# A change to a kernel

A Trainium2 kernel in Tile. Each change is traced through the code before it is run; then its result is given, and at the end why.

## The inputs

From the reference program:

~~~python
D_MODEL = 2048
BATCH = 1
SEQ = 256
DEPTH = 1
SB_HEADS = 8
SB_HEAD_DIM = 128
SB_WIDTH = SB_HEADS * SB_HEAD_DIM
SB_BLOCK = 128
SSD_D_INNER = 2048
SSD_HEAD_DIM = 64
SSD_HEADS = SSD_D_INNER // SSD_HEAD_DIM
SSD_GROUPS = 8
SSD_HEADS_PER_GROUP = SSD_HEADS // SSD_GROUPS
SSD_STATE = 128
SSD_CONV = 4
SSD_CHUNK = 256
SSD_CONV_CH = SSD_D_INNER + 2 * SSD_GROUPS * SSD_STATE
MEM_LEN = 256
MEM_HEADS = 4
MEM_HEAD_DIM = 256
MEM_WIDTH = MEM_HEADS * MEM_HEAD_DIM
N_BRANCHES = 3
NORM_EPS = 1e-6
IN_SPLITS = (SB_WIDTH, SB_WIDTH, SB_WIDTH, SB_WIDTH,
             SSD_D_INNER, SSD_CONV_CH, SSD_HEADS,
             MEM_WIDTH, MEM_WIDTH,
             N_BRANCHES * D_MODEL)
IN_WIDTH = sum(IN_SPLITS)
kernel_name = 'hybrid_stickbreak_ssd_memory_gated'
_drawn_inputs = setup_inputs
def setup_inputs(seed: int = 0) -> dict:
    key = jax.random.key(seed)
    ks = jax.random.split(key, 20)
    def dense(k, fan_in, fan_out):
        return jax.random.normal(k, (DEPTH, fan_in, fan_out), jnp.float32) * fan_in ** -0.5
    def gain(k, dim):
        return 1.0 + 0.02 * jax.random.normal(k, (DEPTH, dim), jnp.float32)
    dt0 = jnp.exp(jax.random.uniform(ks[8], (DEPTH, SSD_HEADS), jnp.float32,
                                     float(np.log(1e-3)), float(np.log(1e-1))))
    dt_bias = dt0 + jnp.log(-jnp.expm1(-dt0))
    a_log = jnp.log(jax.random.uniform(ks[9], (DEPTH, SSD_HEADS), jnp.float32, 1.0, 16.0))
    return {
        'x': jax.random.normal(ks[0], (BATCH, SEQ, D_MODEL), jnp.float32),
        'mem': jax.random.normal(ks[1], (BATCH, MEM_LEN, D_MODEL), jnp.float32),
        'norm_w': gain(ks[2], D_MODEL),
        'mem_norm_w': gain(ks[3], D_MODEL),
        'w_in': dense(ks[4], D_MODEL, IN_WIDTH),
        'b_gate': 0.01 * jax.random.normal(ks[5], (DEPTH, N_BRANCHES * D_MODEL), jnp.float32),
        'conv_w': jax.random.normal(ks[6], (DEPTH, SSD_CONV, SSD_CONV_CH), jnp.float32) * SSD_CONV ** -0.5,
        'conv_b': 0.01 * jax.random.normal(ks[7], (DEPTH, SSD_CONV_CH), jnp.float32),
        'dt_bias': dt_bias,
        'a_log': a_log,
        'd_skip': 1.0 + 0.1 * jax.random.normal(ks[10], (DEPTH, SSD_HEADS), jnp.float32),
        'ssd_norm_w': gain(ks[11], SSD_D_INNER),
        'w_mem_kv': dense(ks[12], D_MODEL, 2 * MEM_WIDTH),
        'w_branch_sb': dense(ks[13], SB_WIDTH, D_MODEL),
        'w_branch_ssd': dense(ks[14], SSD_D_INNER, D_MODEL),
        'w_branch_mem': dense(ks[15], MEM_WIDTH, D_MODEL),
        'w_out': dense(ks[16], D_MODEL, D_MODEL),
        'final_norm_w': 1.0 + 0.02 * jax.random.normal(ks[17], (D_MODEL,), jnp.float32),
    }
def setup_inputs(seed=0):
    import zlib
    import numpy as np
    out = dict(_drawn_inputs(seed))
    spreads = {}
    factors = {'norm_w': 3.555,
     'mem_norm_w': 8.0,
     'b_gate': 26.698,
     'conv_b': 58.076,
     'ssd_norm_w': 48.512,
     'final_norm_w': 8.01,
     'd_skip': 8.0}
    for name, (base, spread) in spreads.items():
        noise = np.random.default_rng([zlib.crc32(name.encode()), seed]).standard_normal(out[name].shape)
        drawn = base * np.exp(spread * noise) if base else spread * noise
        out[name] = __import__('jax').numpy.asarray(drawn.astype(out[name].dtype))
    for name, factor in factors.items():
        out[name] = (out[name] * factor).astype(out[name].dtype)
    return out
~~~

## The kernel

This version passes the check below. Parts that the changes do not touch are left out, as marked.

~~~python
# ... lines 1 to 4 stand in the diff
import concourse.tile as tile
from concourse import mybir
from concourse.masks import make_identity
from concourse._compat import with_exitstack
F32 = mybir.dt.float32
F32R = mybir.dt.float32r
AF = mybir.ActivationFunctionType
ALU = mybir.AluOpType
AX = mybir.AxisListType
P = 128
D = 2048
T = 256
NKT = D // P
GW = 512
# ... lines 19 to 24 stand in the diff
MEM_HEADS = 4
SSD_GROUPS = 8
SSD_HEADS = 32
C_SBQ, C_SBK, C_SBV, C_SBZ = 0, 1024, 2048, 3072
C_SSDZ, C_XBC, C_DT = 4096, 6144, 10240
C_MEMQ, C_MEMZ, C_GATE = 10272, 11296, 12320
# ... lines 31 to 37 left out
):
    nc = tc.nc
    const = ctx.enter_context(tc.tile_pool(name="const", bufs=1))
    big = ctx.enter_context(tc.tile_pool(name="big", bufs=16))
    stage = ctx.enter_context(tc.tile_pool(name="stage", bufs=3))
    tmp = ctx.enter_context(tc.tile_pool(name="tmp", bufs=2))
    sm = ctx.enter_context(tc.tile_pool(name="sm", bufs=4))
    dram = ctx.enter_context(tc.tile_pool(name="dram", bufs=1, space=bass.MemoryType.DRAM))
    psA = ctx.enter_context(tc.tile_pool(name="psA", bufs=4, space=bass.MemoryType.PSUM))
    psB = ctx.enter_context(tc.tile_pool(name="psB", bufs=4, space=bass.MemoryType.PSUM))
    cnt = [0]
    def nm(s):
        cnt[0] += 1
        return f"{s}_{cnt[0]}"
# ... lines 52 to 60 stand in the diff
        return tmp.tile(shape, F32, tag="tq", name=nm(n), bufs=2)
    def small(shape, n="small"):
# ... lines 63 to 71 stand in the diff
    convw = const.tile([P, 4, 32], F32, name="convw")
    normw, ssdw, convb = vecs[:, 0:16], vecs[:, 16:32], vecs[:, 32:64]
    vrows_m = tb([16, P], "vrows_m")
    nc.scalar.dma_start(vrows_m, mem_norm_w.rearrange("(r c) -> r c", c=P))
    ones = const.tile([P, P], F32, name="ones")
    nc.gpsimd.memset(ones, 1.0)
    ident = const.tile([P, P], F32, name="ident")
    make_identity(nc, ident)
    mhalf = const.tile([P, 2], F32, name="mhalf")
    nc.gpsimd.memset(mhalf, -0.5)
# ... lines 82 to 92 stand in the diff
    lower = const.tile([P, P], F32, name="lower")
    nc.gpsimd.affine_select(out=lower, in_=ones, compare_op=ALU.is_ge, fill=0.0,
                            base=0, pattern=[[1, P]], channel_multiplier=-1)
    smask = const.tile([P, 3, P], F32, name="smask")
    nc.gpsimd.memset(smask, 0.0)
    for i in (0, 2):
        nc.gpsimd.affine_select(out=smask[:, i], in_=smask[:, 1], compare_op=ALU.is_gt,
                                fill=NEG, base=0, pattern=[[1, P]], channel_multiplier=-1)
    dmask = const.tile([P, P], F32, name="dmask")
# ... lines 102 to 104 left out
    dtb, arow, drow = hrow[:, 0], hrow[:, 1], hrow[:, 2]
    rs_mem = const.tile([P, 2], F32, name="rs_mem")
    rs_x = const.tile([P, 2], F32, name="rs_x")
    rbc_m = const.tile([P, T], F32, name="rbc_m")
    rbc_x = const.tile([P, T], F32, name="rbc_x")
    dts = const.tile([P, 2, SSD_HEADS], F32, name="dts")
    nac = const.tile([P, 2, SSD_HEADS], F32, name="nac")
    edge = const.tile([P, 2, SSD_HEADS], F32, name="edge")
    def rsqrt_mean(dst, ss, n, k):
        m = small([P, k], "ms")
        nc.gpsimd.tensor_scalar(m, ss, 1.0 / n, EPS, ALU.mult, ALU.add)
        nc.gpsimd.tensor_tensor(dst, m, mhalf[:, 0:k], ALU.pow)
# ... lines 117 to 127 stand in the diff
            self.lo = [slot([P, 8, T], F32R, n + "l") for _ in range(nk // 8)]
# ... lines 129 to 136 stand in the diff
                next(lane[0])
                return
# ... lines 139 to 158 stand in the diff
            raw = load_chunk(w, c0, GW, k0, kc)
            if before is not None:
                before(k0)
            wh = stage.tile([P, kc, GW], F32R, tag="wh", name=nm("wh"))
            wl = stage.tile([P, kc, GW], F32R, tag="wl", name=nm("wl"))
            split(wh, wl, raw)
            for j in range(kc):
                kt = k0 + j
                lh, ll = lhs.at(kt)
                first, last = kt == 0, kt == nk - 1
                if cols:
                    for b in range(4):
                        a = acc[b // 2][:, (b % 2) * T:(b % 2 + 1) * T]
                        bs = slice(b * P, (b + 1) * P)
                        nc.tensor.matmul(a, wh[:, j, bs], lh, start=first and b % 2 == 0,
                                         stop=False, skip_group_check=True)
                        nc.tensor.matmul(a, wh[:, j, bs], ll, start=False, stop=False,
                                         skip_group_check=True)
                        nc.tensor.matmul(a, wl[:, j, bs], lh, start=False, stop=last,
                                         skip_group_check=True)
                    continue
                for t in range(2):
                    a = acc[t]
                    tt = slice(t * P, (t + 1) * P)
                    nc.tensor.matmul(a, lh[:, tt], wh[:, j], start=first, stop=False)
# ... lines 184 to 194 stand in the diff
                nc.vector.tensor_tensor(dst[:, b0 + 2 * pr:b0 + 2 * pr + 2], acc[pr],
                                        scale.unsqueeze(1).to_broadcast([P, 2, T]), ALU.mult)
# ... lines 197 to 207 stand in the diff
                u = tq([P, 2, T], "u")
                nc.vector.tensor_tensor(u, acc[pr], scale.unsqueeze(1).to_broadcast([P, 2, T]),
                                        ALU.mult)
                bs = slice(b0 + 2 * pr, b0 + 2 * pr + 2)
                split(dst.hi[0][:, bs], dst.lo[0][:, bs], u)
        return evac
    def to_split_rows(hi, lo, c0, scales):
        def evac(acc):
            for t in range(2):
                split(hi[:, t, c0:c0 + GW], lo[:, t, c0:c0 + GW], acc[t],
                      scale=scales[:, t:t + 1])
        return evac
    def to_rows(dst, c0, scales):
        def evac(acc):
            for t in range(2):
                nc.scalar.activation(dst[:, t, c0:c0 + GW], acc[t], AF.Copy,
                                     scale=scales[:, t:t + 1])
        return evac
    def load_rows(src, n):
        rows = [slot([P, D], F32, n) for _ in range(2)]
        def part(c0, c1):
            for t in range(2):
                nc.sync.dma_start(rows[t][:, c0:c1], src[t * P:(t + 1) * P, c0:c1])
        return rows, part
    def rows_to_cols(rows, dst, w, k0):
        ps = bank([P, 2, T], "xt")
        for j in range(2):
# ... lines 235 to 251 stand in the diff
    mrows, mload = load_rows(mem, "mrows")
    xrows, xload = load_rows(x, "xrows")
    ss_m = const.tile([P, 2, 4], F32, name="ss_m")
    ss_x = const.tile([P, 2, 4], F32, name="ss_x")
# ... lines 256 to 377 stand in the diff
        for kt in range(NKT):
            for i, part in enumerate(hT.at(kt)):
                nc.tensor.matmul(acc, wd2[:, kt].rearrange("p a b -> p (a b)"), part,
                                 start=(kt + i == 0), stop=(kt == NKT - 1 and i == 1))
            if kt % 4 == 3:
                yield
        dT = tq([64, T], "dT")
        nc.vector.tensor_tensor(dT, acc, rbc_x[0:64], ALU.mult)
        yield
        acc = bank([P, 2, SSD_HEADS], "dtr")
        for t in range(2):
            nc.tensor.matmul(acc[:, t], dT[:, t * P:(t + 1) * P], fold, start=True, stop=True)
        yield
        w = t4([P, 8, 2, SSD_HEADS], "dtw")
        xv, ab, den, r, z, po, adt = (w[:, i] for i in range(7))
        nc.vector.tensor_tensor(xv, acc, dtb.unsqueeze(1).to_broadcast([P, 2, SSD_HEADS]),
# ... lines 394 to 402 stand in the diff
        nc.vector.tensor_tensor(r, r, ab, ALU.mult)
        nc.vector.tensor_tensor(z, r, r, ALU.mult)
        nc.vector.tensor_scalar(po, z, 2.0 / 19.0, 2.0 / 17.0, ALU.mult, ALU.add)
        for k in range(15, 0, -2):
            nc.vector.tensor_tensor(po, po, z, ALU.mult)
            nc.vector.tensor_scalar(po, po, 2.0 / k, None, ALU.add)
            if k % 4 == 3:
                yield
        nc.vector.tensor_tensor(po, po, r, ALU.mult)
        nc.vector.scalar_tensor_tensor(dts.rearrange("p a b -> p (a b)"),
                                       xv.rearrange("p a b -> p (a b)"), 0.0,
                                       po.rearrange("p a b -> p (a b)"), ALU.max, ALU.add)
        nc.vector.tensor_tensor(adt, dts, av.unsqueeze(1).to_broadcast([P, 2, SSD_HEADS]),
                                ALU.mult)
        yield
        ps = bank([P, 3, SSD_HEADS], "acps")
# ... lines 419 to 440 stand in the diff
    for g in range(2):
        gemm(hT, NKT, w_in, C_SBQ + g * GW, to_cols(qS, 4 * g, rbc_x), cols=True)
    for g in range(2):
        gemm(hT, NKT, w_in, C_SBK + g * GW, to_cols(kS, 4 * g, rbc_x), cols=True)
# ... lines 445 to 451 stand in the diff
        nc.tensor.matmul(lg[:, 0:256], kS[:, h, 0:P], qS[:, h], start=True, stop=True)
        nc.tensor.matmul(lg[:, 256:384], kS[:, h, P:T], qS[:, h, P:T], start=True, stop=True)
        yield
# ... lines 455 to 465 stand in the diff
        cu = bank([P, 3 * P], "scu")
        nc.tensor.matmul(cu[:, 0:128], upper, sp[:, 0:128], start=True, stop=True)
        nc.tensor.matmul(cu[:, 128:256], upper, sp[:, 128:256], start=True, stop=False)
        nc.tensor.matmul(cu[:, 128:256], ones, sp[:, 256:384], start=False, stop=True)
# ... lines 470 to 477 stand in the diff
                         skip_group_check=True)
        nc.tensor.matmul(po[:, P:T], vS[:, 1, hs], lm[:, 256:384], start=False, stop=True,
                         skip_group_check=True)
        yield
        o = tq([P, T], "so")
# ... lines 483 to 490 stand in the diff
            for t in range(2):
                nc.scalar.activation(zD[t][:, c0:c0 + GW], acc[t], AF.Copy,
                                     scale=rs_x[:, t:t + 1])
        return evac
    for g in range(4):
        gemm(hT, NKT, w_in, C_SSDZ + g * GW, z_evac(g * GW))
# ... lines 497 to 532 stand in the diff
        xp = bank([P, 2, T], "xp")
        for b in range(2):
            i = 2 * g + b
# ... lines 536 to 543 stand in the diff
        xs = tb([P, 2, T], "xs")
        xe = tq([P, 3, P], "xe")
# ... lines 546 to 594 stand in the diff
        for b in range(2):
# ... lines 596 to 609 stand in the diff
        ps = bank([P, 2, T], "mt")
        for j in range(2):
# ... lines 612 to 626 stand in the diff
        def evac(acc):
            for t in range(2):
                if br == 0:
                    nc.vector.tensor_tensor(merged[t][:, cs], acc[t], sig[:, t], ALU.mult)
                else:
                    nc.vector.tensor_tensor(sig[:, t], acc[t], sig[:, t], ALU.mult)
# ... lines 633 to 646 stand in the diff
            sig = t4([P, 2, GW], "sig")
            gemm(hT, NKT, w_in, C_GATE + g0 + g * GW, gate_evac(g0 + g * GW, sig))
            gemm(src, nk, wb, g * GW, branch_evac(br, g, sig))
    yo = [slot([P, D], F32, "yo") for _ in range(2)]
    fw = slot([P, D], F32, "fw")
    nc.scalar.dma_start(fw, final_norm_w.partition_broadcast(P))
    ssy = const.tile([P, 2, 5], F32, name="ssy")
    msy = const.tile([P, 2], F32, name="msy")
    def out_half(t, g, acc, xr):
        cs = slice(g * GW, (g + 1) * GW)
        nc.vector.tensor_tensor(yo[t][:, cs], acc, xr, ALU.add)
        junk = tq([P, GW], "junk")
        nc.scalar.activation(junk, yo[t][:, cs], AF.Square, accum_out=ssy[:, t, g:g + 1])
        nc.gpsimd.tensor_tensor(yo[t][:, cs], yo[t][:, cs], fw[:, cs], ALU.mult)
        if g == 2:
            s1 = small([P, 1], "fs")
            nc.vector.tensor_reduce(s1, ssy[:, t, 0:3], AX.X, ALU.add)
            nc.vector.tensor_scalar(msy[:, t:t + 1], s1, 1.0 / D, EPS, ALU.mult, ALU.add)
    def last_half(t, acc, xr):
        for i in range(2):
            cs = slice(3 * GW + i * T, 3 * GW + (i + 1) * T)
            ps = slice(i * T, (i + 1) * T)
            nc.vector.tensor_tensor(yo[t][:, cs], acc[:, ps], xr[:, ps], ALU.add)
            junk = tq([P, T], "junk")
            nc.scalar.activation(junk, yo[t][:, cs], AF.Square,
                                 accum_out=ssy[:, t, 3 + i:4 + i])
            nc.gpsimd.tensor_scalar(msy[:, t:t + 1], ssy[:, t, 3 + i:4 + i], 1.0 / D,
                                    msy[:, t:t + 1], ALU.mult, ALU.add)
        rs = small([P, 1], "frs")
        nc.gpsimd.tensor_tensor(rs, msy[:, t:t + 1], mhalf[:, 0:1], ALU.pow)
        cs = slice(3 * GW, D)
        nc.vector.tensor_tensor(yo[t][:, cs], yo[t][:, cs], fw[:, cs], ALU.mult)
        for c0, c1, eng, dma in ((0, 512, nc.vector, nc.sync), (512, 896, nc.scalar, nc.scalar),
                                 (896, 1408, nc.vector, nc.sync),
                                 (1408, 1664, nc.scalar, nc.scalar),
                                 (1664, 2048, nc.vector, nc.sync)):
# ... lines 683 to 693 left out
    def out_evac(g):
        xr = x_chunk(g)
        def evac(acc):
            for t in range(2):
                out_half(t, g, acc[t], xr[:, t])
        return evac
    for g in range(3):
        gemm(mT[0], NKT, w_out, g * GW, out_evac(g))
    g = 3
    xr = x_chunk(g)
    his, los = [], []
    for k0 in range(0, NKT, KC):
        if k0 % 4 == 0:
            his.append(slot([P, 4, GW], F32R, "wlh"))
# ... lines 708 to 713 stand in the diff
        for kt in range(NKT):
            lh, ll = mT[0].at(kt)
            wh, wl = his[kt // 4][:, kt % 4], los[kt // 4][:, kt % 4]
            nc.tensor.matmul(acc, lh[:, tt], wh, start=(kt == 0), stop=False)
            nc.tensor.matmul(acc, lh[:, tt], wl, start=False, stop=False)
            nc.tensor.matmul(acc, ll[:, tt], wh, start=False, stop=(kt == NKT - 1))
# ... lines 720 to 724 left out
def kernel(**inputs):
# ... lines 726 to 730 left out
    for name in _INS:
# ... lines 732 to 735 left out
        args.append(nc.dram_tensor(f"in_{name}_dram", a.shape, mybir.dt.from_np(a.dtype),
# ... lines 737 to 742 left out
~~~

## The check

Each version is built for the chip and then run in the instruction-level simulator with its race detector on. The run must end, and the outputs must be finite and agree with the reference within bounds. A version can fail by a data race, a semaphore race, a deadlock, NaN or inf, wrong values, a read of memory that it has not written, or a refusal by the build. The simulator fills memory that was never written with NaN and refuses most reads of bytes that still belong to an earlier tile. Tile gives a tile its slot at its first write; tiles of one tag take their slots in the order in which the code first writes them, while other ready work may be reordered; a deadlock over slots is found when the kernel is built.

## Change 1, to the kernel above

~~~diff
--- before.py
+++ after.py
@@ -1,4 +1,4 @@
-import math
+import heapq
 from collections import deque
 from contextlib import ExitStack
 import concourse.bass as bass
@@ -19,6 +19,8 @@
 KC = 2
 EPS = 1e-6
 RAWB = 4
+LATE = 3
+STAT = []
 WARM = 8
 NEG = -1.0e30
 SB_HEADS = 8
@@ -52,9 +54,9 @@
     def slot(shape, dt=F32, n="slot"):
         return big.tile(shape, dt, tag="slot", name=nm(n))
     def t4(shape, n="t4"):
-        return tmp.tile(shape, F32, tag="t4", name=nm(n), bufs=3)
+        return tmp.tile(shape, F32, tag="t4", name=nm(n), bufs=2)
     def ta(shape, n):
-        return tmp.tile(shape, F32, tag="ta", name=nm(n), bufs=3)
+        return tmp.tile(shape, F32, tag="ta", name=nm(n), bufs=4)
     def tb(shape, n, dt=F32):
         return tmp.tile(shape, dt, tag="tb", name=nm(n), bufs=4)
     def tq(shape, n):
@@ -63,9 +65,7 @@
         return sm.tile(shape, F32, tag="small", name=nm(n), bufs=12)
     def bank(shape, n="bank"):
         return psB.tile(shape, F32, tag="bank", name=nm(n))
-    pinned = [True]
-    def pin(ins):
-        return tc.keep_in_program_order(ins) if pinned[0] else ins
+    ctx.enter_context(tc.manual_schedule())
     nc.scalar.preload_act_table_set("silu_and_others")
     memw = const.tile([P, 16], F32, name="memw")
     vecs = const.tile([P, 64], F32, name="vecs")
@@ -82,11 +82,13 @@
     fold = const.tile([64, 32], F32, name="fold")
     nc.gpsimd.tensor_tensor(fold, ident[0:64, 0:32], ident[0:64, 32:64], ALU.add)
     warm = bank([P, P], "warm")
-    for _ in range(WARM):
-        nc.tensor.matmul(warm, ones, ones, start=True, stop=True)
+    def keep_warm(n):
+        for _ in range(n):
+            nc.tensor.matmul(warm, ones, ones, start=True, stop=True)
+    keep_warm(WARM)
     vp = bank([P, 16], "vp")
-    pin(nc.tensor.transpose(vp, vrows_m, ident[0:16, 0:16]))
-    pin(nc.vector.tensor_copy(memw, vp))
+    nc.tensor.transpose(vp, vrows_m, ident[0:16, 0:16])
+    nc.vector.tensor_copy(memw, vp)
     upper = const.tile([P, P], F32, name="upper")
     nc.gpsimd.affine_select(out=upper, in_=ones, compare_op=ALU.is_gt, fill=0.0,
                             base=0, pattern=[[-1, P]], channel_multiplier=1)
@@ -117,11 +119,11 @@
     def split(hi, lo, src, scale=None):
         h32 = hi.bitcast(F32)
         if scale is None:
-            pin(nc.scalar.activation(hi, src, AF.Copy))
-            pin(nc.vector.tensor_tensor(lo, src, h32, ALU.subtract))
+            nc.scalar.activation(hi, src, AF.Copy)
+            nc.vector.tensor_tensor(lo, src, h32, ALU.subtract)
         else:
-            pin(nc.scalar.activation(hi, src, AF.Copy, scale=scale))
-            pin(nc.vector.scalar_tensor_tensor(lo, src, scale, h32, ALU.mult, ALU.subtract))
+            nc.scalar.activation(hi, src, AF.Copy, scale=scale)
+            nc.vector.scalar_tensor_tensor(lo, src, scale, h32, ALU.mult, ALU.subtract)
     class Cols:
         def __init__(self, nk, n):
             self.hi = [slot([P, 8, T], F32R, n + "h") for _ in range(nk // 8)]
@@ -129,8 +131,11 @@
         def at(self, kt):
             return self.hi[kt // 8][:, kt % 8], self.lo[kt // 8][:, kt % 8]
     lanes = [deque(), deque()]
-    post = deque()
-    turn = [0]
+    late = []
+    now = [0]
+    def defer(fn, chunks=LATE):
+        cnt[0] += 1
+        heapq.heappush(late, (now[0] + chunks, cnt[0], fn))
     def advance(lane):
         while lane:
             try:
@@ -139,20 +144,27 @@
             except StopIteration:
                 lane.popleft()
     def pump():
-        turn[0] += 1
-        if post:
-            post.popleft()()
-        advance(lanes[turn[0] % 2])
+        now[0] += 1
+        while late and late[0][0] <= now[0]:
+            heapq.heappop(late)[2]()
+        advance(lanes[now[0] % 2])
+    def finish():
+        while lanes[0] or lanes[1]:
+            STAT.append(now[0])
+            for lane in lanes:
+                advance(lane)
     def drain():
-        while lanes[0] or lanes[1] or post:
+        while lanes[0] or lanes[1] or late:
+            STAT.append(now[0])
             pump()
+    def silu(a, chunks=LATE):
+        defer(lambda: nc.scalar.activation(a, a, AF.Silu), chunks)
     def load_chunk(w, c0, width, k0, kc):
         raw = stage.tile([P, kc, width], F32, tag="raw", name=nm("raw"), bufs=RAWB)
         nc.sync.dma_start(
             raw, w[k0 * P:(k0 + kc) * P, c0:c0 + width].rearrange("(k p) n -> p k n", p=P))
         return raw
-    def gemm(lhs, nk, w, c0, evac, cols=False, before=None, pumps=True,
-             sizes=None):
+    def gemm(lhs, nk, w, c0, evac, cols=False, before=None, sizes=None):
         acc = [psA.tile([P, GW], F32, tag="acc", name=nm("acc")) for _ in range(2)]
         k0 = 0
         for kc in sizes or [KC] * (nk // KC):
@@ -184,11 +196,10 @@
                     nc.tensor.matmul(a, lh[:, tt], wl[:, j], start=False, stop=False)
                     nc.tensor.matmul(a, ll[:, tt], wh[:, j], start=False, stop=last)
             k0 += kc
-            if pumps:
-                pump()
+            pump()
         if cols:
             acc = [a.rearrange("p (b t) -> p b t", t=T) for a in acc]
-        evac(acc)
+        defer(lambda: evac(acc))
     def to_cols(dst, b0, scale):
         def evac(acc):
             for pr in range(2):
@@ -197,11 +208,15 @@
         return evac
     def spread(dst, rs):
         dg = tq([P, 2, P], "dg")
+        for t in range(2):
+            nc.vector.tensor_scalar(dg[:, t], ident, rs[:, t:t + 1], None, ALU.mult)
+        yield
         ps = bank([P, T], "rbc")
         for t in range(2):
-            nc.vector.tensor_scalar(dg[:, t], ident, rs[:, t:t + 1], None, ALU.mult)
             nc.tensor.matmul(ps[:, t * P:(t + 1) * P], ones, dg[:, t], start=True, stop=True)
+        yield
         nc.vector.tensor_copy(dst, ps)
+        yield
     def to_split_cols(dst, b0, scale):
         def evac(acc):
             for pr in range(2):
@@ -235,17 +250,19 @@
             for t in range(2):
                 nc.tensor.transpose(ps[:, j, t * P:(t + 1) * P],
                                     rows[t][:, (k0 + j) * P:(k0 + j + 1) * P], ident)
-        for j in range(2):
-            hi, lo = dst.at(k0 + j)
-            split(hi, lo, ps[:, j], scale=w[:, k0 + j:k0 + j + 1])
+        def rest():
+            for j in range(2):
+                hi, lo = dst.at(k0 + j)
+                split(hi, lo, ps[:, j], scale=w[:, k0 + j:k0 + j + 1])
+        return rest
     def row_squares(rows, ss, q):
         for t in range(2):
             junk = tq([P, 512], "junk")
-            pin(nc.scalar.activation(junk, rows[t][:, q * 512:(q + 1) * 512], AF.Square,
-                                     accum_out=ss[:, t, q:q + 1]))
+            nc.scalar.activation(junk, rows[t][:, q * 512:(q + 1) * 512], AF.Square,
+                                     accum_out=ss[:, t, q:q + 1])
     def row_scales(dst, ss):
         s1 = small([P, 2], "s1")
-        pin(nc.vector.tensor_reduce(s1, ss, AX.X, ALU.add))
+        nc.vector.tensor_reduce(s1, ss, AX.X, ALU.add)
         rsqrt_mean(dst, s1, D, 2)
     memT = Cols(NKT, "memT")
     hT = Cols(NKT, "hT")
@@ -256,122 +273,72 @@
     kT = Cols(8, "kT")
     vh = slot([P, 2, 1024], F32R, "vh")
     vl = slot([P, 2, 1024], F32R, "vl")
-    def before0(k0):
-        if k0 % 2:
-            return
-        if k0 == 0:
-            mload(2 * P, 4 * P)
-            mload(4 * P, 8 * P)
-        elif k0 in (2, 4):
-            mload((k0 + 2) * 2 * P, (k0 + 4) * 2 * P)
-        rows_to_cols(mrows, memT, memw, k0)
-    def mem_scales(acc):
-        row_scales(rs_mem, ss_m)
-        to_split_rows(vh, vl, 0, rs_mem)(acc)
-        spread(rbc_m, rs_mem)
-    def x_steps():
-        ps = bank([P, P], "cwp")
-        vrows_a = tb([P, P], "vrows_a")
-        vrows_b = tb([64, P], "vrows_b")
+    rest0 = []
+    vrows_a = tb([P, P], "vrows_a")
+    vrows_b = tb([64, P], "vrows_b")
+    def vec_loads():
         nc.sync.dma_start(vrows_b[0:16], norm_w.rearrange("(r c) -> r c", c=P))
         nc.sync.dma_start(vrows_b[16:32], ssd_norm_w.rearrange("(r c) -> r c", c=P))
         nc.sync.dma_start(vrows_b[32:64], conv_b.rearrange("(r c) -> r c", c=P))
         nc.sync.dma_start(vrows_a, conv_w.rearrange("j (r c) -> (j r) c", c=P))
         for i, v in enumerate((dt_bias, a_log, d_skip)):
             nc.sync.dma_start(hrow[:, i], v.partition_broadcast(P))
-        yield
+    def before0(k0):
+        if k0 == 0:
+            rest = rows_to_cols(mrows, memT, memw, 0)
+            keep_warm(WARM)
+            rest()
+            mload(2 * P, 4 * P)
+        elif k0 == 1:
+            mload(4 * P, 8 * P)
+        else:
+            rest0.pop()()
+            if k0 in (2, 6):
+                mload((k0 + 6) * P, (k0 + 10) * P)
+        if k0 > 0 and k0 < 14:
+            rest0.append(rows_to_cols(mrows, memT, memw, k0 + k0 % 2 + 2 * (k0 % 2 == 0)))
+        if k0 == 6:
+            vec_loads()
+        if k0 >= 8:
+            xload((k0 - 8) * T, (k0 - 6) * T)
+    def x_steps():
+        ps = bank([P, P], "cwp")
         nc.tensor.transpose(ps, vrows_a, ident)
+        ps2 = bank([P, 64], "vecp")
+        nc.tensor.transpose(ps2, vrows_b, ident[0:64, 0:64])
+        yield
         nc.vector.tensor_copy(convw.rearrange("p a b -> p (a b)"), ps)
-        ps = bank([P, 64], "vecp")
-        nc.tensor.transpose(ps, vrows_b, ident[0:64, 0:64])
-        nc.vector.tensor_copy(vecs, ps)
-        yield
-        for k0 in range(0, NKT, 2):
-            rows_to_cols(xrows, hT, normw, k0)
-            if k0 >= 8:
-                row_squares(xrows, ss_x, (k0 - 8) // 2)
+        nc.vector.tensor_copy(vecs, ps2)
+        lanes[1].append(x_pairs(2))
+        yield from x_pairs(0)
+        row_scales(rs_x, ss_x)
+        yield
+        yield from spread(rbc_x, rs_x)
+    def x_pairs(k1):
+        rest = None
+        for k0 in range(k1, NKT, 4):
+            if rest:
+                rest()
+            rest = rows_to_cols(xrows, hT, normw, k0)
+            if k1 == 0:
+                row_squares(xrows, ss_x, k0 // 4)
             yield
-        row_scales(rs_x, ss_x)
-        spread(rbc_x, rs_x)
+        rest()
+        yield
     mload(0, 2 * P)
     def later(acc):
         for q in range(4):
-            post.append(lambda q=q: row_squares(mrows, ss_m, q))
-        post.append(lambda: mem_scales(acc))
-    gemm(memT, NKT, w_mem_kv, 1024, later, before=before0, pumps=False,
+            defer(lambda q=q: row_squares(mrows, ss_m, q), q)
+        defer(lambda: row_scales(rs_mem, ss_m), 3)
+        defer(lambda: to_split_rows(vh, vl, 0, rs_mem)(acc), 5)
+        defer(lambda: lanes[1].appendleft(spread(rbc_m, rs_mem)), 5)
+    gemm(memT, NKT, w_mem_kv, 1024, later, before=before0,
          sizes=[1, 1] + [2] * 7)
-    pinned[0] = False
-    for q in range(4):
-        xload(q * 512, (q + 1) * 512)
     lanes[0].append(x_steps())
     gemm(memT, NKT, w_mem_kv, 1024 + GW, to_split_rows(vh, vl, GW, rs_mem))
     for g in range(2):
         gemm(memT, NKT, w_mem_kv, g * GW, to_split_cols(kT, 4 * g, rbc_m), cols=True)
-    drain()
-    wdt = tb([P, NKT, SSD_HEADS], "wdt")
-    nc.sync.dma_start(wdt, w_in[:, C_DT:C_DT + SSD_HEADS].rearrange("(k p) n -> p k n", p=P))
-    wd2 = tmp.tile([P, NKT, 2, SSD_HEADS], F32R, tag="t4", name=nm("wd2"), bufs=3)
-    split(wd2[:, :, 0], wd2[:, :, 1], wdt)
-    qM = Cols(8, "qM")
-    zM = slot([P, 8, T], F32, "zM")
-    zS = slot([P, 8, T], F32, "zS")
-    for g in range(2):
-        gemm(hT, NKT, w_in, C_MEMQ + g * GW, to_split_cols(qM, 4 * g, rbc_x), cols=True)
-    for dst, c0 in ((zM, C_MEMZ), (zS, C_SBZ)):
-        for g in range(2):
-            gemm(hT, NKT, w_in, c0 + g * GW, to_cols(dst, 4 * g, rbc_x), cols=True)
-    for z in (zM, zS):
-        for q in range(2):
-            ins = nc.scalar.activation(z[:, 4 * q:4 * q + 4], z[:, 4 * q:4 * q + 4], AF.Silu)
-    with tc.issue_after(ins.ins):
-        explog = nc.scalar.preload_act_table_set("natural_log_exp_and_others")
-    oM = Cols(8, "oM")
-    def mem_head(h):
-        lg = bank([P, 2, T], "mlg")
-        for t in range(2):
-            for d in range(2):
-                qh, ql = (a[:, t * P:(t + 1) * P] for a in qM.at(2 * h + d))
-                kh, kl = kT.at(2 * h + d)
-                nc.tensor.matmul(lg[:, t], qh, kh, start=(d == 0), stop=False)
-                nc.tensor.matmul(lg[:, t], qh, kl, start=False, stop=False)
-                nc.tensor.matmul(lg[:, t], ql, kh, start=False, stop=(d == 1))
-        yield
-        mx = small([P, 2], "mx")
-        nc.vector.tensor_reduce(mx, lg, AX.X, ALU.max)
-        nmx = small([P, 2], "nmx")
-        nc.vector.tensor_scalar(nmx, mx, -1.0 / 16.0, None, ALU.mult)
-        pr = ta([P, 2, T], "mpr")
-        sums = small([P, 2], "sums")
-        with tc.issue_after(explog.ins):
-            for t in range(2):
-                nc.scalar.activation(pr[:, t], lg[:, t], AF.Exp, bias=nmx[:, t:t + 1],
-                                     scale=1.0 / 16.0, accum_out=sums[:, t:t + 1])
-        rec = small([P, 2], "rec")
-        nc.vector.reciprocal(rec, sums)
-        for t in range(2):
-            nc.vector.tensor_scalar(pr[:, t], pr[:, t], rec[:, t:t + 1], None, ALU.mult)
-        yield
-        pp = bank([P, 2, T], "mpp")
-        for m in range(2):
-            for t in range(2):
-                nc.tensor.transpose(pp[:, m, t * P:(t + 1) * P], pr[:, t, m * P:(m + 1) * P],
-                                    ident)
-        ph = tb([P, 2, T], "mph", F32R)
-        pl = tb([P, 2, T], "mpl", F32R)
-        split(ph, pl, pp)
-        yield
-        po = bank([P, 2, T], "mpo")
-        for d in range(2):
-            for m in range(2):
-                cs = slice(h * T + d * P, h * T + (d + 1) * P)
-                nc.tensor.matmul(po[:, d], vh[:, m, cs], ph[:, m], start=(m == 0), stop=False)
-                nc.tensor.matmul(po[:, d], vh[:, m, cs], pl[:, m], start=False, stop=False)
-                nc.tensor.matmul(po[:, d], vl[:, m, cs], ph[:, m], start=False, stop=(m == 1))
-        yield
-        o = tq([P, 2, T], "mo")
-        nc.vector.tensor_tensor(o, po, zM[:, 2 * h:2 * h + 2], ALU.mult)
-        split(oM.hi[0][:, 2 * h:2 * h + 2], oM.lo[0][:, 2 * h:2 * h + 2], o)
-        yield
+    finish()
     acT = dram.tile([SSD_HEADS, T], F32, name="acT")
     def dt_steps():
         acc = bank([64, T], "dtp")
@@ -394,9 +361,8 @@
                                 ALU.add)
         av = w[:, 7, 0]
         nc.scalar.activation(ab, xv, AF.Abs)
-        with tc.issue_after(explog.ins):
-            nc.scalar.activation(ab, ab, AF.Exp, scale=-1.0)
-            nc.scalar.activation(av, arow, AF.Exp)
+        nc.scalar.activation(ab, ab, AF.Exp, scale=-1.0)
+        nc.scalar.activation(av, arow, AF.Exp)
         yield
         nc.vector.tensor_scalar(den, ab, 2.0, None, ALU.add)
         nc.vector.reciprocal(r, den)
@@ -419,22 +385,90 @@
         nc.tensor.matmul(ps[:, 0], lower, adt[:, 0], start=True, stop=True)
         nc.tensor.matmul(ps[:, 1], lower, adt[:, 1], start=True, stop=True)
         nc.tensor.matmul(ps[:, 2], ones, adt[:, 0], start=True, stop=True)
+        yield
         nc.vector.tensor_copy(nac, ps[:, 0:2])
         nc.vector.tensor_tensor(edge[:, 0], nac[:, 0], ps[:, 2], ALU.subtract)
         nc.vector.tensor_scalar(edge[:, 1], nac[:, 1], -1.0, None, ALU.mult)
-        with tc.issue_after(explog.ins):
-            nc.scalar.activation(edge, edge, AF.Exp)
+        nc.scalar.activation(edge, edge, AF.Exp)
         yield
         pt = bank([SSD_HEADS, T], "act")
         for t in range(2):
             nc.tensor.transpose(pt[:, t * P:(t + 1) * P], nac[:, t], ident)
+        yield
         at = tq([SSD_HEADS, T], "at")
         nc.vector.tensor_scalar(at, pt, -1.0, None, ALU.mult)
         nc.scalar.dma_start(acT, at)
         yield
-    lanes[0].append(dt_steps())
-    for h in range(MEM_HEADS):
-        lanes[1 - h % 2].append(mem_head(h))
+    wdt = tb([P, NKT, SSD_HEADS], "wdt")
+    nc.sync.dma_start(wdt, w_in[:, C_DT:C_DT + SSD_HEADS].rearrange("(k p) n -> p k n", p=P))
+    wd2 = tmp.tile([P, NKT, 2, SSD_HEADS], F32R, tag="t4", name=nm("wd2"), bufs=2)
+    def start_dt():
+        split(wd2[:, :, 0], wd2[:, :, 1], wdt)
+        lanes[0].append(dt_steps())
+    defer(start_dt, 4)
+    qM = Cols(8, "qM")
+    zM = slot([P, 8, T], F32, "zM")
+    zS = slot([P, 8, T], F32, "zS")
+    for g in range(2):
+        gemm(hT, NKT, w_in, C_MEMQ + g * GW, to_split_cols(qM, 4 * g, rbc_x), cols=True)
+    for dst, c0 in ((zM, C_MEMZ), (zS, C_SBZ)):
+        for g in range(2):
+            gemm(hT, NKT, w_in, c0 + g * GW, to_cols(dst, 4 * g, rbc_x), cols=True)
+    oM = Cols(8, "oM")
+    def mem_head(h):
+        lg = bank([P, 2, T], "mlg")
+        for t in range(2):
+            for d in range(2):
+                qh, ql = (a[:, t * P:(t + 1) * P] for a in qM.at(2 * h + d))
+                kh, kl = kT.at(2 * h + d)
+                nc.tensor.matmul(lg[:, t], qh, kh, start=(d == 0), stop=False)
+                nc.tensor.matmul(lg[:, t], qh, kl, start=False, stop=False)
+                nc.tensor.matmul(lg[:, t], ql, kh, start=False, stop=(d == 1))
+        yield
+        mx = small([P, 2], "mx")
+        nc.vector.tensor_reduce(mx, lg, AX.X, ALU.max)
+        nmx = small([P, 2], "nmx")
+        nc.vector.tensor_scalar(nmx, mx, -1.0 / 16.0, None, ALU.mult)
+        pr = ta([P, 2, T], "mpr")
+        sums = small([P, 2], "sums")
+        for t in range(2):
+            nc.scalar.activation(pr[:, t], lg[:, t], AF.Exp, bias=nmx[:, t:t + 1],
+                                 scale=1.0 / 16.0, accum_out=sums[:, t:t + 1])
+        rec = small([P, 2], "rec")
+        nc.vector.reciprocal(rec, sums)
+        for t in range(2):
+            nc.vector.tensor_scalar(pr[:, t], pr[:, t], rec[:, t:t + 1], None, ALU.mult)
+        yield
+        pp = bank([P, 2, T], "mpp")
+        for m in range(2):
+            for t in range(2):
+                nc.tensor.transpose(pp[:, m, t * P:(t + 1) * P], pr[:, t, m * P:(m + 1) * P],
+                                    ident)
+        yield
+        ph = tb([P, 2, T], "mph", F32R)
+        pl = tb([P, 2, T], "mpl", F32R)
+        split(ph, pl, pp)
+        yield
+        po = bank([P, 2, T], "mpo")
+        for d in range(2):
+            for m in range(2):
+                cs = slice(h * T + d * P, h * T + (d + 1) * P)
+                nc.tensor.matmul(po[:, d], vh[:, m, cs], ph[:, m], start=(m == 0), stop=False)
+                nc.tensor.matmul(po[:, d], vh[:, m, cs], pl[:, m], start=False, stop=False)
+                nc.tensor.matmul(po[:, d], vl[:, m, cs], ph[:, m], start=False, stop=(m == 1))
+        yield
+        o = tq([P, 2, T], "mo")
+        nc.vector.tensor_tensor(o, po, zM[:, 2 * h:2 * h + 2], ALU.mult)
+        split(oM.hi[0][:, 2 * h:2 * h + 2], oM.lo[0][:, 2 * h:2 * h + 2], o)
+        yield
+    def start_mem():
+        nc.scalar.preload_act_table_set("natural_log_exp_and_others")
+        for h in range(MEM_HEADS):
+            lanes[1 - h % 2].append(mem_head(h))
+    for z in (zM, zS):
+        for q in range(2):
+            silu(z[:, 4 * q:4 * q + 4])
+    defer(start_mem)
     qS = slot([P, 8, T], F32, "qS")
     kS = slot([P, 8, T], F32, "kS")
     vS = slot([P, 2, 1024], F32, "vS")
@@ -445,7 +479,6 @@
     for g in range(2):
         gemm(hT, NKT, w_in, C_SBV + g * GW, to_rows(vS, g * GW, rs_x))
     oS = Cols(8, "oS")
-    sb_last = []
     def sb_head(h):
         hs = slice(h * P, (h + 1) * P)
         lg = bank([P, 3 * P], "slg")
@@ -455,11 +488,12 @@
         lm = ta([P, 3 * P], "lm")
         nc.vector.scalar_tensor_tensor(lm, lg, 128.0 ** -0.5,
                                        smask.rearrange("p a b -> p (a b)"), ALU.mult, ALU.add)
+        yield
         sp = tb([P, 3 * P], "sp")
         nc.scalar.activation(sp, lm, AF.Abs)
-        with tc.issue_after(explog.ins):
-            nc.scalar.activation(sp, sp, AF.Exp, scale=-1.0)
-            nc.scalar.activation(sp, sp, AF.Ln, bias=ones[:, 0:1])
+        nc.scalar.activation(sp, sp, AF.Exp, scale=-1.0)
+        nc.scalar.activation(sp, sp, AF.Ln, bias=ones[:, 0:1])
+        yield
         nc.vector.scalar_tensor_tensor(sp, lm, 0.0, sp, ALU.max, ALU.add)
         nc.gpsimd.tensor_tensor(lm, lm, sp, ALU.subtract)
         yield
@@ -470,8 +504,8 @@
         nc.tensor.matmul(cu[:, 256:384], upper, sp[:, 256:384], start=True, stop=True)
         yield
         nc.vector.tensor_tensor(lm, lm, cu, ALU.subtract)
-        with tc.issue_after(explog.ins):
-            sb_last.append(nc.scalar.activation(lm, lm, AF.Exp))
+        yield
+        nc.scalar.activation(lm, lm, AF.Exp)
         yield
         po = bank([P, T], "spo")
         nc.tensor.matmul(po, vS[:, 0, hs], lm[:, 0:256], start=True, stop=False,
@@ -483,8 +517,10 @@
         nc.vector.tensor_tensor(o, po, zS[:, h], ALU.mult)
         split(oS.hi[0][:, h], oS.lo[0][:, h], o)
         yield
-    for h in range(SB_HEADS):
-        lanes[h % 2].append(sb_head(h))
+    def start_sb():
+        for h in range(SB_HEADS):
+            lanes[h % 2].append(sb_head(h))
+    defer(start_sb)
     zD = [slot([P, D], F32, "zD") for _ in range(2)]
     def z_evac(c0):
         def evac(acc):
@@ -497,36 +533,28 @@
     cT = [slot([P, 8, T], F32, "cT") for _ in range(4)]
     def conv_evac(g):
         def evac(acc):
-            for pr in range(2):
-                u2 = tq([P, 2, T], "cu")
-                nc.vector.tensor_tensor(u2, acc[pr], rbc_x.unsqueeze(1).to_broadcast([P, 2, T]),
-                                        ALU.mult)
-                for b in range(2):
-                    post.append(lambda i=4 * g + 2 * pr + b, u=u2[:, b]: taps(u, i))
-        def taps(u, i):
+            for b in range(4):
+                defer(lambda b=b: taps(acc[b // 2][:, b % 2], 4 * g + b), 2 * b)
+        def taps(src, i):
+            u = tmp.tile([P, T], F32, tag="cu", name=nm("cu"), bufs=2)
+            nc.vector.tensor_tensor(u, src, rbc_x, ALU.mult)
             a = cT[i // 8][:, i % 8]
-            nc.scalar.activation(a, u, AF.Identity, bias=convb[:, i:i + 1],
-                                 scale=convw[:, 3, i:i + 1])
+            nc.vector.tensor_scalar(a, u, convw[:, 3, i:i + 1], convb[:, i:i + 1], ALU.mult,
+                                    ALU.add)
             for s in range(1, 4):
                 nc.vector.scalar_tensor_tensor(a[:, s:T], u[:, 0:T - s],
                                                convw[:, 3 - s, i:i + 1], a[:, s:T],
                                                ALU.mult, ALU.add)
         return evac
-    def silu(a):
-        while len(sb_last) < SB_HEADS:
-            yield
-        with tc.issue_after(sb_last[-1].ins):
-            nc.scalar.activation(a, a, AF.Silu)
-        yield
+    waiting = [zD[i // 2][:, (i % 2) * 1024:(i % 2 + 1) * 1024] for i in range(4)]
     for i, g in enumerate((4, 5, 6, 7, 0, 1, 2, 3)):
         gemm(hT, NKT, w_in, C_XBC + g * GW, conv_evac(g), cols=True)
-        if i < 4:
-            lanes[i % 2].append(silu(zD[i // 2][:, (i % 2) * 1024:(i % 2 + 1) * 1024]))
-    while post:
-        pump()
-    for g in (4, 5, 6, 7, 0, 1, 2, 3):
-        lanes[g % 2].append(silu(cT[g // 2][:, 4 * (g % 2):4 * (g % 2) + 4]))
+        waiting.append(cT[g // 2][:, 4 * (g % 2):4 * (g % 2) + 4])
+        if i >= 4:
+            for j in range(3):
+                silu(waiting.pop(0), 10 if not waiting else 1 + j)
     oD = []
+    ssd_done = []
     def ssd_group(g):
         heads = slice(4 * g, 4 * g + 4)
         cs = slice(g * T, (g + 1) * T)
@@ -536,8 +564,12 @@
             for t in range(2):
                 nc.tensor.transpose(xp[:, t, b * P:(b + 1) * P],
                                     cT[i // 8][:, i % 8, t * P:(t + 1) * P], ident)
-        d = t4([P, 4, 2, P], "dec")
-        nc.sync.dma_start(d.rearrange("p h q t -> p h (q t)"), acT[heads].partition_broadcast(P))
+        dec = []
+        for h0 in (4 * g, 4 * g + 2):
+            d = ta([P, 2, 2, P], "dec")
+            nc.scalar.dma_start(d.rearrange("p h q t -> p h (q t)"),
+                                acT[h0:h0 + 2].partition_broadcast(P))
+            dec.append(d)
         yield
         xn = tb([P, 2, T], "xn")
         nc.scalar.activation(xn, xp, AF.Copy)
@@ -546,49 +578,59 @@
         by_head = lambda a: a.rearrange("p (h c) -> p h c", c=64)
         wide = lambda a: a[:, heads].unsqueeze(2).to_broadcast([P, 4, 64])
         xoff = xe[:, 0:2].rearrange("p a b -> p (a b)")
+        for i, d in enumerate(dec):
+            d4 = d.rearrange("p h q t -> p (h q) t")
+            nc.gpsimd.tensor_tensor(d4, d4, dmask.unsqueeze(1).to_broadcast([P, 4, P]), ALU.add)
+            for q in range(2):
+                h2 = slice(4 * g + 2 * i, 4 * g + 2 * i + 2)
+                nc.gpsimd.tensor_tensor(d[:, :, q], d[:, :, q],
+                                        nac[:, q, h2].unsqueeze(2).to_broadcast([P, 2, P]),
+                                        ALU.add)
         for t in range(2):
             nc.gpsimd.tensor_tensor(by_head(xs[:, t]), by_head(xn[:, t]), wide(dts[:, t]),
                                     ALU.mult)
             nc.gpsimd.tensor_tensor(by_head(xn[:, t]), by_head(xn[:, t]), wide(drow), ALU.mult)
         nc.gpsimd.tensor_tensor(by_head(xoff), by_head(xs[:, 0]), wide(edge[:, 0]), ALU.mult)
-        d8 = d.rearrange("p h q t -> p (h q) t")
-        nc.gpsimd.tensor_tensor(d8, d8, dmask.unsqueeze(1).to_broadcast([P, 8, P]), ALU.add)
-        for q in range(2):
-            nc.gpsimd.tensor_tensor(d[:, :, q], d[:, :, q],
-                                    nac[:, q, heads].unsqueeze(2).to_broadcast([P, 4, P]),
-                                    ALU.add)
         cb = bank([P, 4, P], "cb")
         bT, cTT = cT[2], cT[3]
         nc.tensor.matmul(cb[:, 0:2], bT[:, g, 0:P], cTT[:, g], start=True, stop=True)
         nc.tensor.matmul(cb[:, 2], bT[:, g, P:T], cTT[:, g, P:T], start=True, stop=True)
         yield
         nc.scalar.activation(xe[:, 2], cb[:, 1], AF.Copy)
-        nc.scalar.activation(d, d, AF.Exp)
-        yield
-        nc.vector.tensor_tensor(d, d, cb[:, 0:3:2].unsqueeze(1).to_broadcast([P, 4, 2, P]),
-                                ALU.mult)
+        for d in dec:
+            nc.scalar.activation(d, d, AF.Exp)
+        yield
+        for d in dec:
+            nc.vector.tensor_tensor(d, d, cb[:, 0:3:2].unsqueeze(1).to_broadcast([P, 2, 2, P]),
+                                    ALU.mult)
         yield
         y = bank([P, 2, T], "y")
         for e in range(4):
             xc = slice(e * 64, (e + 1) * 64)
             for q in range(2):
-                nc.tensor.matmul(y[:, q, xc], d[:, e, q], xs[:, q, xc], start=True, stop=True)
+                nc.tensor.matmul(y[:, q, xc], dec[e // 2][:, e % 2, q], xs[:, q, xc], start=True, stop=True)
         off = bank([P, T], "off")
         nc.tensor.matmul(off, xe[:, 2], xoff, start=True, stop=True)
         yield
         nc.vector.tensor_tensor(by_head(xoff), by_head(off), wide(edge[:, 1]), ALU.mult)
-        nc.gpsimd.tensor_tensor(xn[:, 1], xn[:, 1], xoff, ALU.add)
+        nc.vector.tensor_tensor(xn[:, 1], xn[:, 1], xoff, ALU.add)
         nc.vector.tensor_tensor(xn, y, xn, ALU.add)
         ss = small([P, 2], "gss")
         for t in range(2):
-            nc.gpsimd.tensor_tensor(xn[:, t], xn[:, t], zD[t][:, cs], ALU.mult)
+            nc.vector.tensor_tensor(xn[:, t], xn[:, t], zD[t][:, cs], ALU.mult)
+        yield
+        for t in range(2):
             nc.scalar.activation(xs[:, t], xn[:, t], AF.Square, accum_out=ss[:, t:t + 1])
         rs = small([P, 2], "grs")
         rsqrt_mean(rs, ss, T, 2)
+        yield
         for t in range(2):
             nc.scalar.activation(zD[t][:, cs], xn[:, t], AF.Copy, scale=rs[:, t:t + 1])
+        ssd_done.append(g)
         yield
     def ssd_cols(g):
+        while len(ssd_done) < SSD_GROUPS:
+            yield
         if not oD:
             oD.append(Cols(NKT, "oD"))
         ot = bank([P, 2, T], "dot")
@@ -596,14 +638,17 @@
             c = (2 * g + b) * P
             for t in range(2):
                 nc.tensor.transpose(ot[:, b, t * P:(t + 1) * P], zD[t][:, c:c + P], ident)
+        yield
         for b in range(2):
             hi, lo = oD[0].at(2 * g + b)
             split(hi, lo, ot[:, b], scale=ssdw[:, 2 * g + b:2 * g + b + 1])
         yield
-    for i in range(SSD_GROUPS):
-        lanes[i % 2].append(ssd_group(i))
-    for i in range(SSD_GROUPS):
-        lanes[i % 2].append(ssd_cols(i))
+    def start_ssd():
+        for i in range(SSD_GROUPS):
+            lanes[i % 2].append(ssd_group(i))
+        for i in range(SSD_GROUPS):
+            lanes[i % 2].append(ssd_cols(i))
+    defer(start_ssd, 4)
     merged = [slot([P, D], F32, "merged") for _ in range(2)]
     mT = []
     def merged_cols(k0):
@@ -612,15 +657,15 @@
             for t in range(2):
                 nc.tensor.transpose(ps[:, j, t * P:(t + 1) * P],
                                     merged[t][:, (k0 + j) * P:(k0 + j + 1) * P], ident)
-        split(mT[0].hi[k0 // 8][:, k0 % 8:k0 % 8 + 2], mT[0].lo[k0 // 8][:, k0 % 8:k0 % 8 + 2],
-              ps)
+        defer(lambda: split(mT[0].hi[k0 // 8][:, k0 % 8:k0 % 8 + 2],
+                            mT[0].lo[k0 // 8][:, k0 % 8:k0 % 8 + 2], ps), 2)
     def gate_evac(c0, sig):
         nc.scalar.dma_start(sig[:, 0], b_gate[c0:c0 + GW].partition_broadcast(P))
         def evac(acc):
             for t in (1, 0):
                 nc.vector.scalar_tensor_tensor(sig[:, t], acc[t], rs_x[:, t:t + 1], sig[:, 0],
                                                ALU.mult, ALU.add)
-            nc.scalar.activation(sig, sig, AF.Sigmoid)
+            defer(lambda: nc.scalar.activation(sig, sig, AF.Sigmoid), 1)
         return evac
     def branch_evac(br, g, sig):
         cs = slice(g * GW, (g + 1) * GW)
@@ -633,14 +678,13 @@
                     nc.gpsimd.tensor_tensor(merged[t][:, cs], merged[t][:, cs], sig[:, t],
                                             ALU.add)
             if br == 2:
-                post.append(lambda: None)
                 for pr in range(2):
-                    post.append(lambda pr=pr: merged_cols(4 * g + 2 * pr))
+                    defer(lambda pr=pr: merged_cols(4 * g + 2 * pr), 1)
         return evac
     branches = ((4096, oM, 8, w_branch_mem), (0, oS, 8, w_branch_sb), (2048, None, 16, w_branch_ssd))
     for br, (g0, src, nk, wb) in enumerate(branches):
         if br == 2:
-            drain()
+            finish()
             mT.append(Cols(NKT, "mT"))
             src = oD[0]
         for g in range(4):
@@ -708,6 +752,7 @@
             los.append(slot([P, 4, GW], F32R, "wll"))
         raw = load_chunk(w_out, g * GW, GW, k0, KC)
         split(his[-1][:, k0 % 4:k0 % 4 + KC], los[-1][:, k0 % 4:k0 % 4 + KC], raw)
+    drain()
     for t in range(2):
         acc = psA.tile([P, GW], F32, tag="acc", name=nm("acc"))
         tt = slice(t * P, (t + 1) * P)
~~~

### Trace

1. Hunks, in order.
   - `import math` becomes `import heapq`; `LATE = 3` and `STAT` are added.
   - Tag t4 goes from 3 to 2 buffers, ta from 3 to 4. `pin` goes and `tc.manual_schedule()` is entered.
   - `keep_warm` reuses bank tile `warm`.
   - `post` becomes the heap `late`, keyed (due, cnt). `finish` is added, `drain` altered, and `silu` becomes deferred.
   - `gemm` always pumps and defers its evac by 3 pumps.
   - `spread`, `rows_to_cols` and the x and mem start-up are split into stages.
   - dt work moves ahead of the MEMQ gemms. The mem, sb and ssd starts are deferred.
   - Conv taps read PSUM directly and use a new tag `cu`, 2 buffers.
   - ssd `dec` becomes two ta tiles, some Pool ops move to Vector, and `ssd_cols` waits on `ssd_done`.
   - Merged splits and the sigmoid are deferred; `drain()` comes before the last matmuls.

2. Space. t4 holds 4096-byte tiles (`sig`: 2·512·4; `wd2`: 16·2·32·4), so it falls by 4096. ta's largest tile is 2048 (`mpr`, `dec`), so it grows by 2048. `cu` adds 2·1024 = 2048. The net is 0 bytes. PSUM pools are unchanged at 4+4 banks.

3. Does every memT column exist before its matmul? The sizes give k0 = 0,1,2,4,...,14. At k0=0 pair 0 is transposed and `rest()` writes it. At k0=1 the index is 1+1 = 2; at k0=2 the pop writes pair 2 and starts 2+0+2 = 4; at k0=12 it pops 12 and starts 14; at k0=14 it pops 14. The mloads cover columns 0-1 before the gemm, 2-3 at k0=0, 4-7 at k0=1, 8-11 at k0=2 and 12-15 at k0=6. Each precedes its transpose. `xload` at 8,10,12,14 covers 0..2048.

4. Mem scales. Gemm 0 ends at now=9. `later` runs at pump 12 and sets squares at 12,13,14,15. `row_scales` is due at 15 with a later cnt than q=3, so it follows it. The V split comes at 17. Gemm 1 pumps 10..17, so accumulator 0 is read before gemm 2 writes. `spread(rbc_m)` goes to the left of lane 1 at 17 and runs at 17,19,21. Its first reader, the kT evac, is at 25+8+3 = 36 (gemm 2 ends at 33), not earlier.

5. x work. Lane 0 runs at even pumps: transposes at 10, copies into `vecs` and `convw` at 12 together with pair 0, pairs 4,8,12 at 14,16,18, the rest at 20, scales at 22, spread at 24..28. Lane 1 takes pairs 2,6,10,14. `normw` is read by `rest` only at 14 or later. `vec_loads` ran at k0=6. Gemm 3 ends at 41, and `finish()` empties both lanes before hT is read. This corrects the idea that late work must also be empty there: only the last kT evac remains, and mem heads come much later.

6. Deferred closures. `defer(lambda: evac(acc))` binds a call-local `acc`; `gate_evac`, `silu` and `merged_cols` bind parameters or locals. Heap entries never compare functions because cnt is unique. The zS evac is due at the same pump as `silu` and `start_mem` but was pushed earlier; likewise vS before `start_sb`.

7. Conv. For a gemm ending at N, evac runs at N+3 and taps at N+3, N+5, N+7, N+9. Blocks are 4g+b, and `acc[b // 2][:, b % 2]` is [P,256], one PSUM input, with two fp32 pointer scalars. Legal for Vector.
   Silu order: i=4 takes three zD parts; i=5 takes zD3, g4, g5; i=6 takes g6, g7, g0; i=7 takes g1, g2 (E+2) and g3 (E+10). Taps of g2 end at E+1 and of g3 at E+9, so every silu follows its taps.

8. Does a tap at N+9 outlive its accumulator slot? psA has 4 buffers, two per gemm. The gemm after next starts right after pump N+8, and its chunk 0 writes its second accumulator before pump N+9. That write needs the slot tap b=3 still reads. So the matmul in the PE queue waits for a Vector instruction written later. Is there a cycle? Vector work in front of that tap is chunk 0's `lo` split, whose `wl` slot depends on earlier matmuls, and older lane work. Pump N+9 may add a `silu` on Scalar. `cu` is freed by Vector itself. Nothing ahead of the tap needs the blocked matmul. With order kept per engine, this is a stall of one tap. If `manual_schedule` held one order across all engines, the build would report a slot deadlock. This stays open as the main risk. The same overlap recurs at the first branch gemm.

9. Big slots, 16. Start: memT 4, hT 4, mrows 2, xrows 2, kT 2, vh, vl = 16. Counting from the end E of the zS gemms: at E+27 kS is the sixteenth (hT 4, kT 2, vh, vl, qM 2, zM, zS, qS, oM 2, kS). vS is written at E+43, after the mem heads end near E+27. For the conv, cT[3] at E+107 makes at most 16; cT[0] at E+123 needs one free, and qS and kS end with the last heads' logits near E+107. `merged` near E+159 joins hT 4, oM 2, oS 2, zD 2, cT 4 = 16, zS and vS being finished. oD comes after cT is dead. The final his/los 8 join mT 4, yo 2, fw = 15, with hT, oD and merged already dead.

10. Small pools. ta: ssd holds 2 `dec` per lane = 4, all used. tb: xn and xs per lane = 4; mem ph, pl = 4, and sb starts after mem. tq: one `xe` per lane = 2; conv no longer uses tq, and the branch evacs do not either. psB: y and off per lane = 4, each freed at that lane's next step, and merged banks appear only after `finish()`. t4: sig g ends 3 pumps into the next gate gemm, before sig g+2. x_chunk's body and tag are left out.

11. ssd reads. `start_ssd` is at E+4 after the conv; group 0 needs g0's silu at E_6+3. Groups 6 and 7 need g3, at E+10, but start tens of pumps later. Each lane needs 32+8 steps, about 80 pumps; branches 0 and 1 give 96. `acT` is written in dt long before the `dec` loads, through a DRAM tile. The spin on `ssd_done` ends, because both lanes' groups precede all cols.

12. Final gemm. Branch 2, g=3 ends at N: merge at N+3, transposes at N+4, splits at N+6, after chunk 5. Chunk 6 reads kt 12,13 next, chunk 7 reads 14,15. The order holds. `drain()` runs out evac 2 before `last_half` reads `msy`.

13. Weighing. No read goes ahead of its write in program order, space is level, and removed `issue_after` blocks only ordered table use. The riskiest new access is the fourth tap reading `acc[1]` at N+9. It is closed by tag slots being released only after all readers and by the Vector queue not depending on the blocked matmul. The forecast is a pass, with slot deadlock at build as the remaining doubt.

Verdict before the run: it passes the check (chance of passing: 71 in 100).

### Result

The version passed the check.

## Why change 1 passed

A near version deadlocked:

~~~text
DeadlockException: Deadlock detected!
Tile cu_1088_7411 (needed by I-7412, InstTensorTensor from kernel.py::540) is waiting for a slot of tag 'tq' of pool 'tmp' (bufs=2); all of that tag's slots are held by xe_1069_7313, xe_1077_7355.
Tile raw_1110_7526 (needed by I-7527, InstDMACopy from kernel.py::164) is waiting for a slot of tag 'raw' of pool 'stage' (bufs=4); all of that tag's slots are held by raw_1089_7420, raw_1092_7441, raw_1096_7463, raw_1105_7497.
Tile acc_1084_7392 (needed by I-7402, InstMatmult from kernel.py::195) is waiting for a slot of tag 'acc' of pool 'psA' (bufs=4); all of that tag's slots are held by acc_1034_7162, acc_1035_7163, acc_1083_7391, acc_993_6890.
[cut]
~~~

From that version to this one:

~~~diff
--- before.py
+++ after.py
@@ -321,6 +321,6 @@
                 rest()
             rest = rows_to_cols(xrows, hT, normw, k0)
-            if k0 in (4, 6, 8, 10):
-                row_squares(xrows, ss_x, (k0 - 4) // 2)
+            if k1 == 0:
+                row_squares(xrows, ss_x, k0 // 4)
             yield
         rest()
@@ -537,5 +537,5 @@
                 defer(lambda b=b: taps(acc[b // 2][:, b % 2], 4 * g + b), 2 * b)
         def taps(src, i):
-            u = tq([P, T], "cu")
+            u = tmp.tile([P, T], F32, tag="cu", name=nm("cu"), bufs=2)
             nc.vector.tensor_tensor(u, src, rbc_x, ALU.mult)
             a = cT[i // 8][:, i % 8]
@@ -555,4 +555,5 @@
                 silu(waiting.pop(0), 10 if not waiting else 1 + j)
     oD = []
+    ssd_done = []
     def ssd_group(g):
         heads = slice(4 * g, 4 * g + 4)
@@ -626,6 +627,9 @@
         for t in range(2):
             nc.scalar.activation(zD[t][:, cs], xn[:, t], AF.Copy, scale=rs[:, t:t + 1])
+        ssd_done.append(g)
         yield
     def ssd_cols(g):
+        while len(ssd_done) < SSD_GROUPS:
+            yield
         if not oD:
             oD.append(Cols(NKT, "oD"))
~~~

The place most easily broken is the fourth conv tap of the last conv gemm, g=3, which ends at pump E. `defer(lambda b=b: taps(...), 2 * b)` puts it at E+9. `defer(start_ssd, 4)` starts both ssd lanes before that, so each lane has written its `xe` by E+8. Those are the two slots of tag `tq`.

`u = tmp.tile([P, T], F32, tag="cu", name=nm("cu"), bufs=2)` gives the tap slots of its own. They are written and read only on the Vector engine, and are done within the tap.

The near version wrote `u = tq([P, T], "cu")`. The message shows `cu_1088_7411` waiting with both slots held by two `xe` tiles. An `xe` is freed only after `nc.vector.tensor_tensor(by_head(xoff), ...)` and the add after it. Both stand later on Vector than the blocked tap, and the code keeps its order under `tc.manual_schedule()`. That is the cycle. The slot rule comes from the message and the stated Tile behaviour. The build stopped, so no program reached a chip.

The waits on `acc_1084` and `raw_1110` follow. `acc_993` is likely the accumulator that the blocked tap still has to read. In this version that tap can run, so the matmul only waits.

The trace in hindsight. Step 10 decided it: "conv no longer uses tq", with one `xe` per lane filling both slots. Step 8 added that "`cu` is freed by Vector itself".

Step 4 is false in "25+8+3 = 36 (gemm 2 ends at 33)". With the first two V gemms ending at 9 and 17, gemm 2 ends at 25 and its kT evac, the first reader of `rbc_m`, runs at 28. The copy at 21 still precedes it.

Step 5 is false in "Gemm 3 ends at 41". It ends at 33. Lane work ends by 28, so the conclusion stands.

Step 8's open doubt is settled: the matmul that waits for an accumulator read by a later Vector tap caused no slot deadlock in the build. Step 10 left one thing open, the unseen body of `x_chunk`.

To carry over. When deferred work such as conv taps can run among generators already started, count which tiles of its tag those generators hold at that pump. Check that freeing one does not need a later instruction on the same engine.
